# Short-convolution, HGRN2 and mixture-of-experts step for prompt and sample tokens

A Trainium2 kernel in raw Bass, and a series of changes to it. Each change is traced through the code, then its result is given.

The kernel runs one layer step over 256 prompt and 64 sample tokens: a normalised input projection, an HGRN2 recurrence and a short convolution, an output projection, and a routed mixture of 32 experts. The projection units and the recurrence steps are interleaved by the static list `SCHED`, with PSUM banks 0 and 1 alternating for the units. The sync engine streams weights through a ring of 16 slots, the tensor engine multiplies, and ACT, the vector engine and gpsimd copy, scale and normalise the results. The normalised rows `h2f` are split into three bf16 parts in `h2p`, which the expert rounds gather with one-hot matmuls. Each engine has its own instruction stream, and counted semaphores such as `unitOut`, `oMM`, `normed`, `resid`, `partDone` and `h2Parts` order the work between them.

## The inputs

The reference program's inputs, by name, type and shape:

~~~text
x_prompt: float32 [1, 256, 1024]
x_sample: float32 [8, 8, 1024]
state_conv: float32 [1, 8, 2, 512]
state_hgrn: float32 [1, 8, 4, 128, 128]
lb_logits: float32 [2, 512]
norm_mix_w: float32 [1, 1024]
w_in: float32 [1, 1024, 3584]
conv_w: float32 [1, 3, 512]
conv_b: float32 [1, 512]
gnorm_w: float32 [1, 512]
w_out: float32 [1, 1024, 1024]
norm_ffn_w: float32 [1, 1024]
router_w: float32 [1, 1024, 32]
router_b: float32 [1, 32]
w_gate: float32 [1, 32, 1024, 1024]
b_gate: float32 [1, 32, 1024]
w_up: float32 [1, 32, 1024, 1024]
b_up: float32 [1, 32, 1024]
w_down: float32 [1, 32, 1024, 1024]
b_down: float32 [1, 32, 1024]
final_norm_w: float32 [1024]
~~~

## The kernel

This version passes the check below. Parts that the changes do not touch are left out, as marked.

~~~python
import concourse.bass as bass
from concourse import mybir
from contextlib import ExitStack
def hybrid_shortconv_hgrn2_moe_step(nc, A):
    f32, bf16, u8 = mybir.dt.float32, mybir.dt.bfloat16, mybir.dt.uint8
    i32, u32 = mybir.dt.int32, mybir.dt.uint32
    ALU, ACT, AX = mybir.AluOpType, mybir.ActivationFunctionType, mybir.AxisListType
    D = 1024
    KT = D // 128
    NP, NSEQ, LS = 256, 8, 8
    NT = NP + NSEQ * LS
    TOK = [(0, 128), (128, 128), (256, 64)]
    NH = 4
    E = 32
    SLOTS = 64
    ROUNDS = NT // SLOTS
    TOPK = 4
    LIMIT, ALPHA, EPS = 7.0, 1.702, 1e-6
    NLEV = 7
    NR = 16
    W_CHUNK = {"f": (0, 8), "q": (2, 6), "i": (4, 10), "g": (6, 12), "cg": (10, 2), "vc": (12, 4), "bg": (14, 0)}
    L_S0, L_BIAS, L_WOUT, L_EXP = 8, 16, 18, 22
    LPE = 12
    PER_BODY = 4
    BODIES = E // PER_BODY
    NO_RING_SEM = {0, 1, 8, 9}
    def ring_value(L):
        special = (L_S0, L_S0 + 1, L_BIAS, L_BIAS + 1)
        return 16 * sum(1 for q in range(L % NR, L + 1, NR) if q not in special)
    UNITS = ([("f", h) for h in range(NH)] + [("q", h) for h in range(NH)]
             + [("i", c, b) for c in range(2) for b in range(3)] + [("g", h) for h in range(NH)]
             + [("cg", c) for c in range(NH)] + [("vc", c) for c in range(NH)] + [("bg", c) for c in range(NH)])
    UIDX = {u: n for n, u in enumerate(UNITS)}
    STEPS = ([("lev", l, p) for l in range(NLEV + 1) for p in range(2)] + [("cross",)] + [("o", h) for h in range(NH)]
             + [("ss", h) for h in range(NH)] + [("ktok",), ("stp",)] + [("sts", h) for h in range(NH)])
    SCHED = []
    left = list(STEPS)
    for n, u in enumerate(UNITS):
        SCHED.append(u)
        for _ in range(0 if n < 8 else 1 + n % 2):
            if left:
                SCHED.append(left.pop(0))
    SCHED += left
    LGB = [5, 0, 1]
    def load_done(L):
        for kind, (l0, _) in W_CHUNK.items():
            if l0 <= L < l0 + 2:
                return 1 + (UIDX[(kind, L - l0, 2)] if kind == "i" else UIDX[(kind, 2 * (L - l0) + 1)])
    ctx = ExitStack()
    with ctx:
        def sb(name, shape, dt=f32):
            return ctx.enter_context(nc.sbuf_tensor(name, shape, dt))
        def sem(name):
            return ctx.enter_context(nc.semaphore(name))
# ... lines 55 to 59 left out
        R4 = sb("R4", [128, 2632])
        def view(region, at, pattern=None, **kw):
            n = 1
            for v in kw.pop("shape"):
                n *= v
            ap = region[:, at:at + n]
            return ap.rearrange(pattern, **kw) if pattern else ap
# ... lines 67 to 93 left out
        G = view(R4, 1536, "p (b s) -> p b s", shape=(3, 128), b=3)
        oh = view(R4, 1536, "p (b k e) -> p b k e", shape=(3, TOPK, E), b=3, k=TOPK)
        GT = view(R4, 1920, "p (n t) -> p n t", shape=(2, NT), n=2)
# ... lines 97 to 126 left out
        P = sb("P", [128, 3, SLOTS], bf16)
        eh = sb("eh", [128, 2, SLOTS], bf16)
        ps = ctx.enter_context(nc.psum_tensor("ps", [128, 8, 512], f32))
        def banks(a, n, rows, cols):
            return ps[0:rows, a:a + n, 0:cols]
# ... lines 132 to 169 left out
        biasRaw = ring[:, L_BIAS % NR:L_BIAS % NR + 2, :].rearrange("p s n -> p (s n)")
        def slot_k(L, cols):
            return ring[:, L % NR, :].rearrange("p (k n) -> p k n", n=cols)
        def later_blocks(ap, l):
            lead = " ".join("abc"[:len(ap.shape) - 1])
            v = ap.rearrange(f"{lead} (n two t) -> {lead} n two t", two=2, t=1 << (l - 1))
            return v[:, :, 1, :] if len(ap.shape) == 2 else v[:, :, :, 1, :]
        START = 1
        def credit(eng, *sems):
            for s in sems:
                eng.sem_inc(s, START)
        def further_rounds(eng, one_round):
            rounds = eng.value_load(roundsT[0:1, :], min_val=1, max_val=ROUNDS)
            with eng.If(rounds > 1):
                with eng.Fori(1, ROUNDS) as r:
                    with eng.If(rounds > r):
                        one_round(r)
                        eng.nop()
                    with eng.Else():
                        eng.nop()
                eng.nop()
            with eng.Else():
                eng.nop()
        block = ctx.enter_context(nc.Block())
        @block.sync
        def _(sp):
            def load_expert(e, j, s):
                m, c = divmod(j, 4)
                sp.dma_start(ring[:, s, :].rearrange("p (k n) -> p k n", n=D),
                             w_exp[m][e, :, 2 * c:2 * c + 2, :]).then_inc(ringIn[s], 16)
            def load_in(L, col):
                sp.dma_start(slot_k(L, 256), w_in[:, :, 256 * col:256 * col + 256]).then_inc(ringIn[L % NR], 16)
            for b, (t0, n) in enumerate(TOK):
                src = A["x_prompt"][0, t0:t0 + n, :] if b < 2 else A["x_sample"].rearrange("s t d -> (s t) d")
                sp.dma_start(x[0:n, b, :], src).then_inc(xIn[b], 16)
            sp.dma_start(consts[:], A["consts"]).then_inc(constIn, 16)
            for kind in ("f", "q", "i", "g"):
                for j in range(2):
                    load_in(W_CHUNK[kind][0] + j, W_CHUNK[kind][1] + j)
            sp.dma_start(s0, A["state_hgrn"][0].rearrange("b h k v -> k (b h) v")).then_inc(s0In, 16)
            for kind in ("cg", "vc", "bg"):
                for j in range(2):
                    load_in(W_CHUNK[kind][0] + j, W_CHUNK[kind][1] + j)
            sp.wait_ge(projMM, load_done(1))
            for m in range(3):
                for part in range(4):
                    sp.dma_start(biasRaw[32 * part:32 * part + 32, D * m:D * m + D], b_exp[m]).then_inc(biasIn, 16)
            for c in range(4):
                sp.wait_ge(projMM, load_done(L_WOUT + c - NR))
                sp.dma_start(slot_k(L_WOUT + c, D), w_out[:, 2 * c:2 * c + 2, :]).then_inc(ringIn[(L_WOUT + c) % NR], 16)
            for n in range(LPE * PER_BODY):
                L = L_EXP + n
                before = L - NR
                if before in (L_S0, L_S0 + 1):
                    sp.wait_ge(s0Out, 16)
                elif before in (L_BIAS, L_BIAS + 1):
                    sp.wait_ge(biasDone, 1)
                elif before < L_WOUT:
                    sp.wait_ge(projMM, load_done(before))
                elif before < L_EXP:
                    sp.wait_ge(woutMM, 3)
                else:
                    sp.wait_ge(wUsed, n - NR + 1 + START)
                load_expert(n // LPE, n % LPE, L % NR)
            def body(first, it):
                for n in range(LPE * PER_BODY):
                    sp.wait_ge(wUsed, (first + (n - NR + 1)) + it * (LPE * PER_BODY) + START)
                    load_expert(it * PER_BODY + n // LPE, n % LPE, (L_EXP + n) % NR)
            with sp.Fori(1, BODIES) as it:
                body(0, it)
            sp.wait_ge(roundsDone, 1)
            def all_loads(r):
                with sp.Fori(0, BODIES) as it:
                    body(r * (LPE * E), it)
            further_rounds(sp, all_loads)
            yp = A["y_prompt"][0].rearrange("(b p) d -> b p d", p=128)
            for b, (t0, n) in enumerate(TOK):
                sp.wait_ge(finDone, b + 1)
                dst = yp[b] if b < 2 else A["y_sample"].rearrange("s t d -> (s t) d")
                sp.dma_start(dst, yout[0:n, b, :]).then_inc(yOut, 16)
            sp.wait_ge(yOut, 48)
            sp.wait_ge(s0Out, 16)
            sp.wait_ge(stOut, 16)
            sp.wait_ge(tailOut, 32)
        @block.gpsimd
        def _(pool):
            credit(pool, ehDone)
            pool.dma_start(rw[:], A["router_w"][0].rearrange("(k p) e -> p k e", p=128)).then_inc(routerIn, 16)
            pool.dma_start(rb[:], A["router_b"][0].partition_broadcast(128)).then_inc(routerIn, 16)
            for h in range(NH):
                if h == 0:
                    pool.wait_ge(oMM, NH)
                    pool.wait_ge(f8Out, 1)
                if h == 1:
# ... lines 264 to 267 left out
                                   seqMask[0:64, :].unsqueeze(2).broadcast_to([64, 8, 128]), ALU.mult).then_inc(vSelDone, 1)
                pool.tensor_tensor(s0v[:, :, h, :], s0v[:, :, h, :], f8[:, h, :].unsqueeze(2).broadcast_to([128, 8, 128]),
                                   ALU.mult).then_inc(s0Scaled, 1)
            pool.wait_ge(stSOut, NH)
            pool.dma_start(A["new_hgrn_sample"][0].rearrange("b h k v -> k (b h) v"), s0).then_inc(s0Out, 16)
            for n in range(2):
                pool.wait_ge(unitOut[n], len(UNITS) // 2)
            pool.tensor_copy(tail[:, :, 0:2], u[:, :, NP:NP + 2])
            pool.tensor_copy(tail[:, :, 2:18].rearrange("p c (s w) -> p c s w", w=2),
                             u[:, :, NP + 2:].rearrange("p c (s w) -> p c s w", w=10)[:, :, :, 8:10]).then_inc(tailIn, 1)
            pool.wait_ge(woutMM, 3)
            pool.dma_start(fnw, A["final_norm_w"].partition_broadcast(128)).then_inc(fnwIn, 16)
            for b in (1, 2):
                n = TOK[b][1]
                hf = h2f[0:n, b % 2, :]
                pool.wait_ge(partDone, 2 * b + 1)
                pool.wait_ge(normed, b + 1)
                pool.tensor_tensor(hf, hf, h2p[0:n, 0, b, :], ALU.subtract).then_inc(resid, 1)
                pool.wait_ge(partDone, 2 * b + 2)
                pool.wait_ge(resid, b + 1)
                pool.tensor_tensor(h2p[0:n, 2, b, :], hf, h2p[0:n, 1, b, :], ALU.subtract).then_inc(h2Parts, 1)
            def pick(value, par):
                pool.sem_inc(aloneP, 1)
                pool.tensor_copy(eh[:, par, :], expCol[:, value].broadcast_to([128, SLOTS])).then_inc(ehDone, 1)
            pool.wait_ge(tailIn, 1)
            def one_round(r):
                pool.wait_ge(ehDone, r * (E + 1) + START)
                pool.wait_ge(wUsed, r * (LPE * E) + START)
                pick(slice(0, 1), 0)
                with pool.Fori(0, BODIES) as it:
                    for j in range(PER_BODY):
                        pool.wait_ge(wUsed, r * (LPE * E) + (it * (LPE * PER_BODY) + LPE * j) + START)
                        pick(bass.ds(it * PER_BODY + (j + 1), 1), (j + 1) % 2)
# ... lines 301 to 304 left out
        def _(act):
# ... lines 306 to 309 left out
            act.wait_ge(epsOut, 1)
            act.activation(st[:, 22:23], epsT[:], ACT.Sqrt).then_inc(warm, 1)
            for b, (t0, n) in enumerate(TOK):
                act.wait_ge(xIn[b], 16)
                if b:
                    act.wait_ge(ssqDone, b)
                act.activation(junk[0:n], x[0:n, b, :], ACT.Square, accum_out=st[0:n, b:b + 1]).then_inc(ssqDone, 1)
                act.wait_ge(ssqDone, b + 1)
                act.activation(st[0:n, 3 + b:4 + b], st[0:n, b:b + 1], ACT.Sqrt, bias=epsT[0:n, :], scale=1.0 / D)\
# ... lines 319 to 321 left out
            for item in SCHED:
# ... lines 323 to 331 left out
                    act.activation(kS[:, h, :], src, ACT.Sigmoid, scale=-1.0).then_inc(out, 1)
                elif kind == "q":
                    act.activation(q[:, item[1], :], src, ACT.Copy).then_inc(out, 1)
                elif kind == "i":
                    _, c, b = item
                    act.wait_ge(maskOut, 1)
                    act.activation(v[0:TOK[b][1], b, 256 * c:256 * c + 256], ps[0:TOK[b][1], n % 2, 0:256], ACT.Copy)\
                       .then_inc(out, 1)
                elif kind == "g":
                    act.activation(g[:, item[1], :], src, ACT.Sigmoid).then_inc(gSig, 1)
                elif kind == "cg":
                    act.activation(cv[:, item[1], :], src, ACT.Copy).then_inc(out, 1)
                elif kind == "cross":
                    act.wait_ge(levMM, 2 * (NLEV + 1) + 1)
                    act.activation(sc[:, :, 256:384], ps[:, 6, :].rearrange("p (h t) -> p h t", h=4), ACT.Copy)\
                       .then_inc(crossOut, 1)
                elif kind == "o":
                    h = item[1]
                    act.wait_ge(oMM, h + 1)
                    act.activation(sc[:, h, 0:NT], ps[:, 2 + h, 0:NT], ACT.Square).then_inc(oSq, 1)
                elif kind == "ss":
# ... lines 353 to 355 left out
                elif kind == "ktok":
                    act.wait_ge(kTokMM, 1)
                    act.wait_ge(mixDone, NH)
                    act.activation(kTok[:, 0:8, :].rearrange("p n d -> p (n d)"), ps[:, 6:8, :].rearrange("p a n -> p (a n)"),
                                   ACT.Copy)
                    act.activation(kTok[0:64, 8:12, :].rearrange("p n d -> p (n d)"), ps[0:64, 2, :], ACT.Copy).then_inc(kTokOut, 1)
                elif kind == "stp":
                    act.wait_ge(stPMM, 1)
                    act.activation(stP.rearrange("p h d -> p (h d)"), ps[:, 3, :], ACT.Copy).then_inc(stPOut, 1)
            act.wait_ge(stPOut, 1)
            act.dma_start(A["new_hgrn_prompt"][0, 0].rearrange("h k v -> k h v"), stP).then_inc(stOut, 16)
            b3 = bias3.rearrange("p m d -> p (m d)")
            act.wait_ge(biasIn, 16 * 12)
            act.wait_ge(tailIn, 1)
            act.activation(b3, biasRaw[:, 0:3 * D], ACT.Copy).then_inc(biasPart, 1)
            act.wait_ge(biasRest, 1)
            act.activation(b3[64:128], biasRaw[64:128, 0:3 * D], ACT.Copy).then_inc(biasPart, 1)
            act.wait_ge(biasRest, 2)
            act.activation(b3[96:128], biasRaw[96:128, 0:3 * D], ACT.Copy).then_inc(biasDone, 1)
            act.wait_ge(tailMM, 1)
            act.activation(tailT[0:18, :], ps[0:18, 7, :], ACT.Copy).then_inc(tailTOut, 1)
            act.wait_ge(tailTOut, 1)
            act.dma_start(A["new_conv_prompt"][0, 0], tailT[0:2, :]).then_inc(tailOut, 16)
            act.dma_start(A["new_conv_sample"][0].rearrange("b w c -> (b w) c"), tailT[2:18, :]).then_inc(tailOut, 16)
            act.wait_ge(stOut, 16)
            def root2(b):
                t0, n = TOK[b]
                act.wait_ge(x2Done, b + 1)
                if b == 2:
                    act.wait_ge(h2Parts, 1)
                act.activation(h2f[0:n, b % 2, :], x[0:n, b, :], ACT.Square, accum_out=st[0:n, 9 + b:10 + b]).then_inc(ssq2Done, 1)
                act.wait_ge(ssq2Done, b + 1)
                act.activation(st[0:n, 12 + b:13 + b], st[0:n, 9 + b:10 + b], ACT.Sqrt, bias=epsT[0:n, :], scale=1.0 / D)\
                   .then_inc(root2Done, 1)
            def part(b, p):
                n = TOK[b][1]
                act.wait_ge(resid if p else normed, b + 1)
                act.activation(h2p[0:n, p, b, :], h2f[0:n, b % 2, :], ACT.Copy).then_inc(partDone, 1)
            def exps(b):
                act.wait_ge(mxDone, b + 1)
                act.activation(ex[:, b, :], lg[:, b, 0:4], ACT.Exp).then_inc(exDone, 1)
            def bring_table(func, n):
                act.wait_ge(warm, n)
                act.activation(st[:, 22:23], epsT[:], func).then_inc(warm, 1)
            bring_table(ACT.Sqrt, 1)
            root2(0)
            part(0, 0)
            part(0, 1)
            root2(1)
            exps(0)
            part(1, 0)
            part(1, 1)
            bring_table(ACT.Sqrt, 2)
            root2(2)
            exps(1)
            part(2, 0)
            exps(2)
            part(2, 1)
            bring_table(ACT.Sigmoid, 3)
            act.wait_ge(tailOut, 32)
            def one_round(r):
                p0, e0 = r * (E + 1), r * E
                def prefetch(m, scattered, par):
                    act.wait_ge(xgMM, m + 1 + START)
                    act.wait_ge(xgTMM, m + START)
                    act.activation(xgs, ps[:, 3, :], ACT.Copy).then_inc(xgOut, 1)
                    act.wait_ge(gtMM, m + 1 + START)
                    act.wait_ge(scatMM, scattered + START)
                    act.activation(GT[:, par, :], ps[:, 5, 0:NT], ACT.Copy).then_inc(gtOut, 1)
                prefetch(p0, e0 * 3, 0)
                with act.Fori(0, BODIES) as it:
                    for j in range(PER_BODY):
# ... lines 428 to 434 left out
                        act.wait_ge(wUsed, e * LPE + START)
                        act.activation(hidT, ps[:, 4, :], ACT.Copy).then_inc(hidTOut, 1)
                        act.wait_ge(wUsed, e * LPE + LPE + START)
                        act.wait_ge(scatMM, e * 3 + 3 + START)
                        act.activation(ysb, ps[:, 2, :], ACT.Copy).then_inc(yEvac, 1)
            one_round(0)
            act.wait_ge(roundsDone, 1)
            further_rounds(act, one_round)
            bring_table(ACT.Sqrt, 4)
            for b, (t0, n) in enumerate(TOK):
                act.wait_ge(moeDone, b + 1)
                if b:
                    act.wait_ge(finSq, b)
                act.activation(junk2[0:n], x[0:n, b, :], ACT.Square, accum_out=st[0:n, b:b + 1]).then_inc(finSq, 1)
                act.wait_ge(finSq, b + 1)
                act.activation(st[0:n, 3 + b:4 + b], st[0:n, b:b + 1], ACT.Sqrt, bias=epsT[0:n, :], scale=1.0 / D)\
                   .then_inc(finRoot, 1)
        @block.vector
        def _(dve):
            count = {}
            def did(ins, s=step):
                ins.then_inc(s, 1)
                count[s.name] = count.get(s.name, 0) + 1
                return s, count[s.name]
            def need(*done):
                for s, n in done:
                    dve.wait_ge(s, n)
            credit(dve, posShift, prep, prepG, aDone, uDone, tDone, hidDone, xgTOut, accDone)
            TT, TS, STT = dve.tensor_tensor, dve.tensor_scalar, dve.scalar_tensor_tensor
            did(dve.memset(epsT[:], EPS), epsOut)
            did(dve.memset(u[:, :, 0:2], 0.0))
            did(dve.memset(comb[:], 0.0))
            did(dve.memset(posm[:], 0.0))
            did(dve.memset(lg[:], 0.0))
            did(dve.memset(mif[:], 0.0))
            dve.wait_ge(constIn, 16)
            did(dve.tensor_copy(trib[:], tri))
            did(dve.tensor_copy(onesb[:], ones))
            for b, (t0, n) in enumerate(TOK):
                dve.wait_ge(rootDone, b + 1)
                need(did(dve.reciprocal(st[0:n, 6 + b:7 + b], st[0:n, 3 + b:4 + b])))
                TS(rowScale[0:n, b, :], ident[0:n, :], st[0:n, 6 + b:7 + b], None, ALU.mult).then_inc(scaleDone, 1)
            dve.wait_ge(parMM, 1)
            need(did(dve.tensor_copy(par[:], ps[:, 0, 0:44]), parOut))
            LB, CW, CB, GN, NM, NF = 0, 8, 20, 24, 28, 36
# ... lines 480 to 488 left out
                                ps[:, 1, 0:64].rearrange("p (c s w) -> p c s w", c=4, w=2)), histOut)
            dve.wait_ge(expDone, 1)
            need(did(TT(lbW[:, 3, :], lbW[:, 1, :], lbW[:, 2, :], ALU.add)))
            need(did(dve.reciprocal(lbW[:, 4, :], lbW[:, 3, :])))
            need(did(TT(lb[:], lbW[:, 1, :], lbW[:, 4, :], ALU.mult)))
            need(did(TS(oml[:], lb[:], -1.0, 1.0, ALU.mult, ALU.add)))
            dve.wait_ge(maskInSem, 16)
            did(dve.tensor_copy(levMask[:], maskIn), maskOut)
            dve.wait_ge(routerIn, 32)
            did(TT(rw[:], rw[:], par[:, NF:NF + 8].unsqueeze(2).broadcast_to([128, 8, E]), ALU.mult))
            pairs = lambda ap, p: ap[:, 2 * p:2 * p + 2, :]
            fk, gk = {}, {}
            fp = {}
            for item in SCHED:
# ... lines 503 to 506 left out
                if kind == "f":
                    h = item[1]
                    dve.wait_ge(unitOut[n % 2], n // 2 + 1)
                    did(TS(fdec[:, h, :], fdec[:, h, :], oml[:, h:h + 1], lb[:, h:h + 1], ALU.mult, ALU.add))
                    fk[h] = did(TS(kS[:, h, :], kS[:, h, :], oml[:, h:h + 1], None, ALU.mult), kScaled)
# ... lines 512 to 515 left out
                elif kind == "vc":
                    c = item[1]
                    m = UIDX[("cg", c)]
                    dve.wait_ge(unitOut[m % 2], m // 2 + 1)
                    dve.wait_ge(projMM, n + 1)
                    us = u[:, c, NP + 2:].rearrange("p (s w) -> p s w", w=10)
                    did(TT(u[:, c, 2:NP + 2], src[:, 0:NP], cv[:, c, 0:NP], ALU.mult))
                    TT(us[:, :, 2:10], src[:, NP:NT].rearrange("p (s w) -> p s w", w=8),
                       cv[:, c, NP:NT].rearrange("p (s w) -> p s w", w=8), ALU.mult).then_inc(unitOut[n % 2], 1)
                elif kind == "bg":
                    c = item[1]
                    m = UIDX[("vc", c)]
                    dve.wait_ge(unitOut[m % 2], m // 2 + 1)
                    us = u[:, c, NP + 2:].rearrange("p (s w) -> p s w", w=10)
                    cp, cs = cv[:, c, 0:NP], cv[:, c, NP:NT].rearrange("p (s w) -> p s w", w=8)
# ... lines 531 to 595 left out
            b3 = bias3.rearrange("p m d -> p (m d)")
            TT(biasRaw[64:128, 0:3 * D], biasRaw[64:128, 0:3 * D], b3[64:128], ALU.subtract).then_inc(biasRest, 1)
            dve.wait_ge(biasPart, 2)
            dve.wait_ge(biasRest, 1)
            TT(biasRaw[96:128, 0:3 * D], biasRaw[96:128, 0:3 * D], b3[96:128], ALU.subtract).then_inc(biasRest, 1)
            WB = [0, 2, 4]
            def add_mixer(b):
                t0, n = TOK[b]
                dve.wait_ge(woutMM, b + 1)
                if b < 2:
                    TT(x[0:n, b, :], x[0:n, b, :], ps[0:n, WB[b]:WB[b] + 2, :].rearrange("p a n -> p (a n)"), ALU.add)\
                        .then_inc(x2Done, 1)
                else:
                    did(TT(x[0:n, b, 0:512], x[0:n, b, 0:512], ps[0:n, WB[b], :], ALU.add))
                    TT(x[0:n, b, 512:1024], x[0:n, b, 512:1024], ps[64:64 + n, WB[b], :], ALU.add).then_inc(x2Done, 1)
            def norm_rows(b):
                t0, n = TOK[b]
                dve.wait_ge(x2TMM, b + 1)
                if b:
                    dve.wait_ge(lgMM, b)
                dve.tensor_copy(x2T[:, :, 0:n], ps[:, 6:8, :].rearrange("p a (k t) -> p (a k) t", t=128)[:, :, 0:n])\
                    .then_inc(x2TOut, 1)
                dve.wait_ge(root2Done, b + 1)
                need(did(dve.reciprocal(st[0:n, 15 + b:16 + b], st[0:n, 12 + b:13 + b])))
                dve.wait_ge(x2Done, b + 1)
                TS(h2f[0:n, b % 2, :], x[0:n, b, :], st[0:n, 15 + b:16 + b], None, ALU.mult).then_inc(normed, 1)
            def remainders():
                hf = h2f[:, 0, :]
                dve.wait_ge(partDone, 1)
                dve.wait_ge(normed, 1)
                TT(hf, hf, h2p[:, 0, 0, :], ALU.subtract).then_inc(resid, 1)
                dve.wait_ge(partDone, 2)
                dve.wait_ge(resid, 1)
                did(TT(h2p[:, 2, 0, :], hf, h2p[:, 1, 0, :], ALU.subtract), h2Parts)
            def choose(b):
                n = TOK[b][1]
                four = [128, TOPK, E]
                dve.wait_ge(lgMM, b + 1)
                need(did(STT(lg[0:n, b, :], ps[0:n, LGB[b], E * b:E * b + E], st[0:n, 15 + b:16 + b], rb[0:n, :], ALU.mult, ALU.add)))
                need(did(dve.max(mx[0:n, b, :], lg[0:n, b, :])))
                need(did(dve.max_index(mi[0:n, b, :], mx[0:n, b, :], lg[0:n, b, :])))
                did(TS(lg[0:n, b, 0:4], mx[0:n, b, 0:4], mx[0:n, b, 0:1], None, ALU.subtract), mxDone)
                need(did(dve.tensor_copy(mif[0:n, b, :], mi[0:n, b, :])))
                need(did(TT(oh[:, b], expId.unsqueeze(1).broadcast_to(four), mif[:, b, 0:4].unsqueeze(2).broadcast_to(four),
                            ALU.is_equal)))
                dve.tensor_reduce(sel[0:n, b, :], oh[0:n, b].rearrange("p k e -> p e k"), AX.X, ALU.max).then_inc(selDone, 1)
            def weigh(b0, b1):
                nb = b1 - b0
                dve.wait_ge(exDone, b1)
                e_, s_, o_ = ex[:, b0:b1, :], st[:, 18 + b0:18 + b1], oh[:, b0:b1]
                need(did(dve.tensor_reduce(s_, e_, AX.X, ALU.add)))
                need(did(dve.reciprocal(s_, s_)))
                need(did(TT(e_, e_, s_.unsqueeze(2).broadcast_to([128, nb, 4]), ALU.mult)))
                need(did(TT(o_, o_, e_.unsqueeze(3).broadcast_to([128, nb, TOPK, E]), ALU.mult)))
                need(did(dve.tensor_reduce(comb[:, b0:b1, 0:E], o_.rearrange("p b k e -> p b e k"), AX.X, ALU.add)))
            add_mixer(0)
            norm_rows(0)
            remainders()
            add_mixer(1)
            choose(0)
            weigh(0, 1)
            norm_rows(1)
            add_mixer(2)
            norm_rows(2)
            choose(1)
            choose(2)
            for b, (t0, n) in enumerate(TOK):
                dve.wait_ge(posMM, 3)
                dve.wait_ge(selDone, b + 1)
                did(STT(posm[0:n, b, 0:E], ps[0:n, 5, 128 + E * b:128 + E * b + E], 1.0, sel[0:n, b, :], ALU.add, ALU.mult), posOut)
            dve.wait_ge(posOut, 3)
            dve.wait_ge(stOut, 16)
            dve.wait_ge(tailOut, 32)
            def count_rounds():
                need(did(dve.tensor_reduce(cmax[0:1, :], ps[0:1, 5, 256:256 + E], AX.X, ALU.max)))
                need(did(TS(st[0:1, 0:8], roundStart[0:1, :], cmax[0:1, 0:1], None, ALU.is_lt)))
                need(did(dve.tensor_reduce(cmax[0:1, :], st[0:1, 0:8], AX.X, ALU.add)))
                did(dve.tensor_copy(roundsT[0:1, :], cmax[0:1, :]), roundsDone)
            def one_round(r):
                p0, e0 = r * (E + 1), r * E
                def prepare(m, col):
                    dve.wait_ge(xgMM, m + START)
                    for b, (t0, n) in enumerate(TOK):
                        ins = TS(P[0:n, b, :], iota2[0:n, 0:SLOTS], posm[0:n, b, col], None, ALU.is_equal)
                    ins.then_inc(prep, 1)
                    if isinstance(r, int) and isinstance(m, int):
                        weigh(1, 3)
                    dve.wait_ge(gtMM, m + START)
                    for b, (t0, n) in enumerate(TOK):
                        ins = TS(G[0:n, b, :], iota2[0:n, :], posm[0:n, b, col], comb[0:n, b, col], ALU.is_equal, ALU.mult)
                    ins.then_inc(prepG, 1)
                def gathered(m):
                    dve.wait_ge(xgTMM, m + 1 + START)
                    TT(xgT.rearrange("p (c a s) -> p c a s", c=4, a=2),
                       ps[:, 3, :].rearrange("p (c a s) -> p c a s", c=4, a=2),
                       par[:, NF:NF + 8].rearrange("p (a c) -> p c a", a=2).unsqueeze(3).broadcast_to([128, 4, 2, SLOTS]),
                       ALU.mult).then_inc(xgTOut, 1)
                def add_rows(e):
                    for b, (t0, n) in enumerate(TOK):
                        dve.wait_ge(scatMM, e * 3 + (b + 1) + START)
                        dve.wait_ge(accDone, e * 3 + b + START)
                        TT(x[0:n, b, :], x[0:n, b, :], ps[0:n, 6:8, :].rearrange("p a n -> p (a n)"), ALU.add)\
                            .then_inc(accDone, 1)
# ... lines 699 to 731 left out
            further_rounds(dve, one_round)
            dve.wait_ge(fnwIn, 16)
            def final_scale(b):
                n = TOK[b][1]
                dve.wait_ge(finRoot, b + 1)
                need(did(dve.reciprocal(st[0:n, 6 + b:7 + b], st[0:n, 3 + b:4 + b])))
                STT(yout[0:n, b, :], x[0:n, b, :], st[0:n, 6 + b:7 + b], fnw[0:n], ALU.mult, ALU.mult).then_inc(finDone, 1)
            for b, (t0, n) in enumerate(TOK):
                dve.wait_ge(lastMM, b + 1)
                TT(x[0:n, b, :], x[0:n, b, :], ps[0:n, 2 * b:2 * b + 2, :].rearrange("p a n -> p (a n)"), ALU.add).then_inc(moeDone, 1)
                if b:
                    final_scale(b - 1)
# ... lines 744 to 746 left out
        def _(pe):
            MM, TR = pe.matmul, pe.transpose
            credit(pe, wUsed, xgMM, gtMM, xgTMM, hidTMM, scatMM)
            pe.wait_ge(constIn, 16)
            pe.wait_ge(parIn, 16)
            TR(ps[:, 0, 0:44], parRows[:], ident[0:44, 0:44]).then_inc(parMM, 1)
# ... lines 753 to 758 left out
            pe.wait_ge(histIn, 16)
            for c in range(4):
                ins = TR(ps[:, 1, 16 * c:16 * c + 16], histRows[0:16, 128 * c:128 * c + 128], ident[0:16, 0:16])
            ins.then_inc(histMM, 1)
            pe.wait_ge(hTOut, 3)
            pe.wait_ge(histOut, 1)
            for item in SCHED:
                kind = item[0]
                if item in UIDX:
                    n = UIDX[item]
                    l0 = W_CHUNK[kind][0]
                    if n >= 2:
                        pe.wait_ge(unitOut[n % 2], n // 2)
                    if kind == "i":
                        _, c, b = item
                        t0, nt = TOK[b]
                        L = l0 + c
                        pe.wait_ge(ringIn[L % NR], ring_value(L))
                        for k in range(KT):
                            ins = MM(ps[0:nt, n % 2, 0:256], hT[:, k, t0:t0 + nt], slot_k(L, 256)[:, k, :],
                                     start=(k == 0), stop=(k == KT - 1))
                    else:
                        L, half = l0 + item[1] // 2, item[1] % 2
                        pe.wait_ge(ringIn[L % NR], ring_value(L))
                        for k in range(KT):
                            ins = MM(ps[:, n % 2, 0:NT], slot_k(L, 256)[:, k, 128 * half:128 * half + 128], hT[:, k, :],
                                     start=(k == 0), stop=(k == KT - 1))
                    ins.then_inc(projMM, 1)
                elif kind == "lev":
                    _, l, p = item
                    if l == 0:
                        for kk in ("f", "q"):
                            for h in (2 * p, 2 * p + 1):
                                m = UIDX[(kk, h)]
                                pe.wait_ge(unitOut[m % 2], m // 2 + 1)
                        pe.wait_ge(kScaled, 2 * p + 2)
                    else:
# ... lines 796 to 811 left out
                elif kind == "o":
# ... lines 813 to 816 left out
                    o = ps[:, 2 + h, :]
                    hv = slice(128 * h, 128 * h + 128)
                    MM(o[:, 0:128], v[:, 0, hv], sc[:, h, 0:128], start=True, stop=False, skip_group_check=True)
                    MM(o[:, 128:256], v[:, 0, hv], sc[:, h, 256:384], start=False, stop=False, skip_group_check=True)
                    MM(o[:, 128:256], v[:, 1, hv], sc[:, h, 128:256], start=False, stop=False, skip_group_check=True)
                    MM(o[:, NP:NT], v[0:64, 2, hv], sc[0:64, h, 384:448], start=False, stop=False, skip_group_check=True)
                    for s in range(NSEQ):
                        t = NP + LS * s
                        ins = MM(o[:, t:t + LS], s0v[:, s, h, :], qP[:, h, t:t + LS], start=False, stop=True, skip_group_check=True)
                    ins.then_inc(oMM, 1)
                elif kind == "ss":
                    h = item[1]
                    pe.wait_ge(oSq, h + 1)
                    if h >= 2:
                        pe.wait_ge(oRoot, h - 1)
                    MM(ps[:, 6 + h % 2, 0:NT], ones, sc[:, h, 0:NT], start=True, stop=True).then_inc(ssMM, 1)
                elif kind == "ktok":
                    pe.wait_ge(oRoot, NH)
                    pe.wait_ge(levOut, 2 * (NLEV + 1) + 1)
                    pe.wait_ge(mixDone, 1)
# ... lines 837 to 843 left out
                elif kind == "stp":
                    pe.wait_ge(kTokOut, 1)
                    pe.wait_ge(mixDone, NH)
                    for h in range(NH):
                        for b in range(2):
# ... lines 849 to 860 left out
            def tails():
                pe.wait_ge(tailIn, 1)
                for c in range(4):
                    ins = TR(ps[0:18, 7, 128 * c:128 * c + 128], tail[:, c, :], ident)
                ins.then_inc(tailMM, 1)
            def wout(b, k_tiles):
                t0, n = TOK[b]
                for k in k_tiles:
                    L = L_WOUT + k // 2
                    w = slot_k(L, D)[:, k % 2, :]
                    if b == 0 and k % 2 == 0:
                        pe.wait_ge(ringIn[L % NR], ring_value(L))
                    for half in range(2):
                        dst = ps[0:n, 2 * b + half, :] if b < 2 else ps[64 * half:64 * half + 64, 4, :]
                        ins = MM(dst, mixT[:, k, t0:t0 + n], w[:, 512 * half:512 * half + 512], start=(k == 0), stop=(k == KT - 1))
                if k == KT - 1:
                    ins.then_inc(woutMM, 1)
            def turn_x2(b):
                t0, n = TOK[b]
                pe.wait_ge(x2Done, b + 1)
                if b:
                    pe.wait_ge(x2TOut, b)
                else:
                    pe.wait_ge(tailTOut, 1)
                for k in range(KT):
                    ins = TR(ps[:, 6 + k // 4, 128 * (k % 4):128 * (k % 4) + n], x[0:n, b, 128 * k:128 * k + 128], ident[0:n, 0:n])
                ins.then_inc(x2TMM, 1)
            def logits(b):
                t0, n = TOK[b]
                pe.wait_ge(x2TOut, b + 1)
                for k in range(KT):
                    ins = MM(ps[0:n, LGB[b], E * b:E * b + E], x2T[:, k, 0:n], rw[:, k, :], start=(k == 0), stop=(k == KT - 1))
                ins.then_inc(lgMM, 1)
            def positions(b):
                t0, n = TOK[b]
                pe.wait_ge(selDone, b + 1)
                for a in range(b):
                    MM(ps[0:n, 5, 128 + E * b:128 + E * b + E], onesb[:, 0:n], sel[:, a, :], start=(a == 0), stop=False)
                ins = MM(ps[0:n, 5, 128 + E * b:128 + E * b + E], trib[0:n, 0:n], sel[0:n, b, :], start=(b == 0), stop=True)
                if b == 2:
                    for a, (_, na) in enumerate(TOK):
                        ins = MM(ps[:, 5, 256:256 + E], onesb[0:na, :], sel[0:na, a, :], start=(a == 0), stop=(a == 2))
                ins.then_inc(posMM, 1)
            pe.wait_ge(mixDone, NH)
            pe.wait_ge(unitOut[0], len(UNITS) // 2)
            pe.wait_ge(unitOut[1], len(UNITS) // 2)
            wout(0, range(KT))
            tails()
            pe.wait_ge(stPOut, 1)
            wout(1, range(KT // 2))
            turn_x2(0)
            wout(1, range(KT // 2, KT))
            logits(0)
            pe.wait_ge(stSOut, NH)
            wout(2, range(KT // 2))
            turn_x2(1)
# ... lines 917 to 920 left out
            for b in range(3):
                positions(b)
            pe.wait_ge(h2Parts, 1)
            pe.wait_ge(biasDone, 1)
            def one_round(r):
                p0, e0 = r * (E + 1), r * E
                def gather(m):
                    pe.wait_ge(prep, m + 1 + START)
                    pe.wait_ge(xgTOut, m + START)
                    for b, (t0, n) in enumerate(TOK):
                        if b:
                            pe.wait_ge(h2Parts, b + 1)
                        for part in range(3):
                            for half in range(2):
                                ins = MM(ps[64 * half:64 * half + 64, 3, :], P[0:n, b, :],
                                         h2p[0:n, part, b, 512 * half:512 * half + 512],
                                         start=(b == 0 and part == 0), stop=(b == 2 and part == 2))
                    ins.then_inc(xgMM, 1)
                def turn_gates(m):
                    pe.wait_ge(roundsDone, 1)
                    pe.wait_ge(prepG, m + 1 + START)
                    pe.wait_ge(gtOut, m + START)
                    for b, (t0, n) in enumerate(TOK):
                        ins = TR(ps[:, 5, t0:t0 + n], G[0:n, b, :], ident[0:n, 0:n])
                    ins.then_inc(gtMM, 1)
                def turn(m):
                    pe.wait_ge(xgOut, m + 1 + START)
                    for c in range(4):
                        ins = TR(ps[:, 3, 128 * c:128 * c + 128], xgs[:, 128 * c:128 * c + 128], ident)
                    ins.then_inc(xgTMM, 1)
                def scatter(b, e, par):
                    t0, n = TOK[b]
                    pe.wait_ge(accDone, e * 3 + b + START)
                    if n == 64:
                        pe.sem_inc(aloneT, 1)
                    for half in range(2):
                        ins = MM(ps[0:n, 6 + half, :], GT[64 * half:64 * half + 64, par, t0:t0 + n],
                                 ysb[64 * half:64 * half + 64, :], start=True, stop=True)
                    ins.then_inc(scatMM, 1)
# ... lines 960 to 986 left out
                        def scatter_before(b, e=e, m0=m0, j=j):
                            if b == 0:
                                pe.wait_ge(yEvac, e + START)
                                pe.wait_ge(gtOut, m0 + START)
                            scatter(b, e, (j + 1) % 2)
# ... lines 992 to 1021 left out
_IN = ["x_prompt", "x_sample", "state_conv", "state_hgrn", "w_in", "w_out", "router_w", "router_b", "w_gate", "b_gate",
       "w_up", "b_up", "w_down", "b_down", "final_norm_w"]
_ROWS = ["lb_logits", "conv_w", "conv_b", "gnorm_w", "norm_mix_w", "norm_ffn_w"]
_OUT = [("y_prompt", (1, 256, 1024)), ("y_sample", (8, 8, 1024)), ("new_conv_prompt", (1, 1, 2, 512)),
        ("new_hgrn_prompt", (1, 1, 4, 128, 128)), ("new_conv_sample", (1, 8, 2, 512)),
        ("new_hgrn_sample", (1, 8, 4, 128, 128))]
def _constants():
    import numpy as np
    p = np.arange(128)
    slots = np.tile(np.arange(1, 65), 2)
    pick = (p[:, None] % 32 == np.arange(34)[None]) & (p[:, None] // 32 != 1)
    parts = [np.eye(128), p[:, None] < p[None], np.ones((128, 128)), np.broadcast_to(slots, (128, 128)), pick,
             np.broadcast_to(64 * np.arange(8), (128, 8)), p[:, None] // 8 == np.arange(8)[None],
             np.broadcast_to(np.arange(32), (128, 32))]
    consts = np.ascontiguousarray(np.concatenate([a.astype(np.float32) for a in parts], axis=1))
    s, t = p[:, None], p[None]
    lev = [(s // (2 * n) == t // (2 * n)) & (s // n % 2 == 0) & (t // n % 2 == 1) for n in (1, 2, 4, 8, 16, 32, 64)]
    return consts, np.ascontiguousarray(np.stack(lev, axis=1).astype(np.float32))
def kernel(**inputs):
# ... lines 1041 to 1047 left out
    aps = {n: nc.dram_tensor("in_" + n, a.shape, mybir.dt.from_np(a.dtype), kind="ExternalInput").ap()
           for n, a in arrays.items()}
    for n, shape in _OUT:
        aps[n] = nc.dram_tensor(n, shape, mybir.dt.float32, kind="ExternalOutput").ap()
# ... lines 1052 to 1055 left out
~~~

## The check

Each version is built for the chip and then run in the instruction-level simulator with its race detector on. The run must end, and the outputs must be finite and agree with the reference within bounds. A version can fail by a data race (a PSUM bank conflict among them), a semaphore race, a deadlock, NaN or inf, wrong values, a read of memory that it has not written, or a refusal by the build. The simulator fills memory that was never written with NaN and refuses most reads of bytes that still belong to an earlier tile.

## Change 1, to the kernel above

~~~diff
--- before.py
+++ after.py
@@ -275,8 +275,6 @@
             pool.tensor_copy(tail[:, :, 0:2], u[:, :, NP:NP + 2])
             pool.tensor_copy(tail[:, :, 2:18].rearrange("p c (s w) -> p c s w", w=2),
                              u[:, :, NP + 2:].rearrange("p c (s w) -> p c s w", w=10)[:, :, :, 8:10]).then_inc(tailIn, 1)
-            pool.wait_ge(woutMM, 3)
-            pool.dma_start(fnw, A["final_norm_w"].partition_broadcast(128)).then_inc(fnwIn, 16)
             for b in (1, 2):
                 n = TOK[b][1]
                 hf = h2f[0:n, b % 2, :]
@@ -286,6 +284,8 @@
                 pool.wait_ge(partDone, 2 * b + 2)
                 pool.wait_ge(resid, b + 1)
                 pool.tensor_tensor(h2p[0:n, 2, b, :], hf, h2p[0:n, 1, b, :], ALU.subtract).then_inc(h2Parts, 1)
+            pool.wait_ge(woutMM, 3)
+            pool.dma_start(fnw, A["final_norm_w"].partition_broadcast(128)).then_inc(fnwIn, 16)
             def pick(value, par):
                 pool.sem_inc(aloneP, 1)
                 pool.tensor_copy(eh[:, par, :], expCol[:, value].broadcast_to([128, SLOTS])).then_inc(ehDone, 1)
@@ -404,9 +404,9 @@
             root2(1)
             exps(0)
             part(1, 0)
-            part(1, 1)
             bring_table(ACT.Sqrt, 2)
             root2(2)
+            part(1, 1)
             exps(1)
             part(2, 0)
             exps(2)
@@ -656,8 +656,8 @@
             weigh(0, 1)
             norm_rows(1)
             add_mixer(2)
+            choose(1)
             norm_rows(2)
-            choose(1)
             choose(2)
             for b, (t0, n) in enumerate(TOK):
                 dve.wait_ge(posMM, 3)
@@ -762,7 +762,8 @@
             ins.then_inc(histMM, 1)
             pe.wait_ge(hTOut, 3)
             pe.wait_ge(histOut, 1)
-            for item in SCHED:
+            beside = None
+            for at, item in enumerate(SCHED):
                 kind = item[0]
                 if item in UIDX:
                     n = UIDX[item]
@@ -781,8 +782,11 @@
                         L, half = l0 + item[1] // 2, item[1] % 2
                         pe.wait_ge(ringIn[L % NR], ring_value(L))
                         for k in range(KT):
+                            if beside:
+                                beside(k)
                             ins = MM(ps[:, n % 2, 0:NT], slot_k(L, 256)[:, k, 128 * half:128 * half + 128], hT[:, k, :],
                                      start=(k == 0), stop=(k == KT - 1))
+                        beside = None
                     ins.then_inc(projMM, 1)
                 elif kind == "lev":
                     _, l, p = item
@@ -820,10 +824,16 @@
                     MM(o[:, 128:256], v[:, 0, hv], sc[:, h, 256:384], start=False, stop=False, skip_group_check=True)
                     MM(o[:, 128:256], v[:, 1, hv], sc[:, h, 128:256], start=False, stop=False, skip_group_check=True)
                     MM(o[:, NP:NT], v[0:64, 2, hv], sc[0:64, h, 384:448], start=False, stop=False, skip_group_check=True)
-                    for s in range(NSEQ):
+                    def state_part(s, h=h, o=o):
                         t = NP + LS * s
                         ins = MM(o[:, t:t + LS], s0v[:, s, h, :], qP[:, h, t:t + LS], start=False, stop=True, skip_group_check=True)
-                    ins.then_inc(oMM, 1)
+                        if s == NSEQ - 1:
+                            ins.then_inc(oMM, 1)
+                    if at + 1 < len(SCHED) and SCHED[at + 1] in UIDX:
+                        beside = state_part
+                    else:
+                        for s in range(NSEQ):
+                            state_part(s)
                 elif kind == "ss":
                     h = item[1]
                     pe.wait_ge(oSq, h + 1)
~~~

The change moves the fnw load, part(1, 1) and choose(1) to later or earlier points on their engines, and lets the tensor engine interleave the state_part matmuls with the next projection unit. Two things are to be checked: whether every deferred state_part matmul and its oMM increment is issued before any wait needing it, and whether the new orders of part(1, 1), root2(2), choose(1) and norm_rows(2) form no circular wait.

From head 0 on, `SCHED` runs `("o", 0)`, `("cg", 2)`, `("o", 1)`, `("cg", 3)`, `("o", 2)`, `("o", 3)`, `("vc", 0)`. Heads 0, 1 and 3 are deferred into units 20, 21 and 22, none of kind `i`, whose 8 passes issue all 8 parts. These units first wait for the copies of units 18, 19 and 20; the last stands on ACT behind `oMM` 1, issued within unit 20. The first `ss`, which needs `oSq`, follows unit 22. By the Trainium skill's PSUM page, a unit's `start` clears bits in its own bank, 0 or 1; the parts add in bank `2 + h`.

`part(1, 1)` needs `resid` 2, which gpsimd adds after `partDone` 3 (`part(1, 0)`) and `normed` 2 (`norm_rows(1)`). `root2(2)` needs `h2Parts` 1 from `remainders` and `x2Done` 3 from `add_mixer(2)`, both ahead of `choose(1)`. `choose(1)` waits for `lgMM` 2, which `norm_rows(2)` awaits before its first instruction. `norm_rows(2)` needs `root2Done` 3, now ahead of `part(1, 1)`. The `fnw` load keeps its `woutMM` wait. No wait points back.

Verdict: it passes the check.

Result: the version passed the check.

## Change 2, to the kernel above

~~~diff
--- before.py
+++ after.py
@@ -281,10 +281,10 @@
                 n = TOK[b][1]
                 hf = h2f[0:n, b % 2, :]
                 pool.wait_ge(partDone, 2 * b + 1)
-                pool.wait_ge(normed, b + 1)
+                pool.wait_ge(resid, 2 * b + 1)
                 pool.tensor_tensor(hf, hf, h2p[0:n, 0, b, :], ALU.subtract).then_inc(resid, 1)
                 pool.wait_ge(partDone, 2 * b + 2)
-                pool.wait_ge(resid, b + 1)
+                pool.wait_ge(resid, 2 * b + 2)
                 pool.tensor_tensor(h2p[0:n, 2, b, :], hf, h2p[0:n, 1, b, :], ALU.subtract).then_inc(h2Parts, 1)
             def pick(value, par):
                 pool.sem_inc(aloneP, 1)
~~~

The change makes the gpsimd loop over blocks 1 and 2 wait on resid at 2 * b + 1 and 2 * b + 2, where it waited on normed and resid at b + 1. Two things are to be checked: whether the h2f rows from norm_rows are complete before the first subtraction reads them, and whether the increments of resid reach each of these counts.

`norm_rows(1)` writes `h2f` and increments `normed`. On ACT, `part(1, 0)` waits for `normed` 2 and gives `partDone` its third increment. gpsimd still waits for `partDone` 3 ahead of its first subtraction of block 1, so the rows are written before it reads them. The first place holds.

`resid` gets one increment from `remainders`, for block 0, and one from the first subtraction of each pass of the gpsimd loop; `norm_rows` adds to `normed`. At `b` = 1 the new wait asks for 3 while the count is 1. The further increments are the loop's own and stand behind this wait, so gpsimd blocks itself.

The other engines follow. On ACT, `part(1, 1)` waits for `resid` 2 ahead of `root2(2)`, so `root2Done` stays at 2. On the vector engine `norm_rows(2)` waits for 3, and `choose(1)` behind it never gives `selDone` its second count, which the tensor engine awaits in `positions(1)`. The count of `resid` stays at 1, a deadlock.

Verdict: it deadlocks.

Result: the version deadlocked.

~~~text
DeadlockException: Deadlock detected!
simulate(): machine quiescent with 26 timeline(s) still parked — deadlock:
  core 0 I-125: parked on SemWait { wait: SyncWait { sync_type: semaphore, id: 146, ant_name: Some("w_used"), wait_mode: sem_ge_imm, wait_value: Some(2), wait_reg: None }, receive_overhead_ns: 0 }
  core 0 I-1311: parked on SemWait { wait: SyncWait { sync_type: semaphore, id: 186, ant_name: Some("resid"), wait_mode: sem_ge_imm, wait_value: Some(2), wait_reg: None }, receive_overhead_ns: 8 }
  core 0 I-1313: parked on DeviceAcquire { device: Engine { engine: Activation, component: WAIT_STAGE }, role: OTHER, parts: DeviceParts { mask: 65535, mode: 0 } }
  core 0 I-1315: parked on DeviceAcquire { device: Engine { engine: Activation, component: WAIT_STAGE }, role: OTHER, parts: DeviceParts { mask: 65535, mode: 0 } }
[cut]
~~~

## Change 3, to the kernel above

~~~diff
--- before.py
+++ after.py
@@ -389,7 +389,7 @@
                    .then_inc(root2Done, 1)
             def part(b, p):
                 n = TOK[b][1]
-                act.wait_ge(resid if p else normed, b + 1)
+                act.wait_ge(resid, 2 * b + p + 1)
                 act.activation(h2p[0:n, p, b, :], h2f[0:n, b % 2, :], ACT.Copy).then_inc(partDone, 1)
             def exps(b):
                 act.wait_ge(mxDone, b + 1)
~~~

The change makes part wait on resid at 2 * b + p + 1 for both values of p, where it waited on normed or resid at b + 1. Two things are to be checked: whether resid can reach each count without an increment that itself waits on the partDone of that part, and whether each count implies that norm_rows or the subtraction has written h2f.

On ACT, `part(0, 0)` now waits for `resid` 1. The first increment of `resid` comes from the subtraction in `remainders`, which opens with `dve.wait_ge(partDone, 1)`, a count that `part(0, 0)` itself raises. gpsimd's increments stand behind `pool.wait_ge(woutMM, 3)` and `partDone` 3. The first place breaks at count 1.

The circle closes as follows. ACT holds at `resid` 1 with 0. The vector engine holds at `partDone` 1 with 0, so `add_mixer(1)` behind it leaves `x2Done` at 1. The tensor engine has finished block 0 and both halves of block 1, so `woutMM` is 2; `wout(2, range(KT // 2))` stops short of `KT - 1` and adds nothing, and `turn_x2(1)` waits for `x2Done` 2. gpsimd holds at `woutMM` 3, ahead of its subtractions.

The second place is a fault as well: `norm_rows` raises `normed`, so `resid` 1 would mean that the subtraction had already replaced the rows `part(0, 0)` copies. The stall comes before any such copy.

Verdict: it deadlocks.

Result: the version deadlocked.

~~~text
DeadlockException: Deadlock detected!
simulate(): machine quiescent with 16 timeline(s) still parked — deadlock:
  Core 0: PL waits for PE, PE waits for DVE, DVE waits for ACT, ACT waits for PL.
  The program has branches, so an instruction said to be still to come may never run.
  Core 0: PL is stuck at I-988 (DMACopy, kernel.py:279): wout_mm (Sem142) is 2 and m
~~~

## Change 4, on top of change 1

~~~diff
--- before.py
+++ after.py
@@ -28,9 +28,10 @@
         special = (L_S0, L_S0 + 1, L_BIAS, L_BIAS + 1)
         return 16 * sum(1 for q in range(L % NR, L + 1, NR) if q not in special)
     UNITS = ([("f", h) for h in range(NH)] + [("q", h) for h in range(NH)]
-             + [("i", c, b) for c in range(2) for b in range(3)] + [("g", h) for h in range(NH)]
+             + [("i", c, b) for c in range(2) for b in range(2)] + [("i", 0, 2)] + [("g", h) for h in range(NH)]
              + [("cg", c) for c in range(NH)] + [("vc", c) for c in range(NH)] + [("bg", c) for c in range(NH)])
     UIDX = {u: n for n, u in enumerate(UNITS)}
+    UNITS_OF = [(len(UNITS) + 1) // 2, len(UNITS) // 2]
     STEPS = ([("lev", l, p) for l in range(NLEV + 1) for p in range(2)] + [("cross",)] + [("o", h) for h in range(NH)]
              + [("ss", h) for h in range(NH)] + [("ktok",), ("stp",)] + [("sts", h) for h in range(NH)])
     SCHED = []
@@ -45,7 +46,7 @@
     def load_done(L):
         for kind, (l0, _) in W_CHUNK.items():
             if l0 <= L < l0 + 2:
-                return 1 + (UIDX[(kind, L - l0, 2)] if kind == "i" else UIDX[(kind, 2 * (L - l0) + 1)])
+                return 1 + (UIDX[(kind, 0, 2)] if kind == "i" else UIDX[(kind, 2 * (L - l0) + 1)])
     ctx = ExitStack()
     with ctx:
         def sb(name, shape, dt=f32):
@@ -199,10 +200,10 @@
                              w_exp[m][e, :, 2 * c:2 * c + 2, :]).then_inc(ringIn[s], 16)
             def load_in(L, col):
                 sp.dma_start(slot_k(L, 256), w_in[:, :, 256 * col:256 * col + 256]).then_inc(ringIn[L % NR], 16)
+            sp.dma_start(consts[:], A["consts"]).then_inc(constIn, 16)
             for b, (t0, n) in enumerate(TOK):
                 src = A["x_prompt"][0, t0:t0 + n, :] if b < 2 else A["x_sample"].rearrange("s t d -> (s t) d")
                 sp.dma_start(x[0:n, b, :], src).then_inc(xIn[b], 16)
-            sp.dma_start(consts[:], A["consts"]).then_inc(constIn, 16)
             for kind in ("f", "q", "i", "g"):
                 for j in range(2):
                     load_in(W_CHUNK[kind][0] + j, W_CHUNK[kind][1] + j)
@@ -275,17 +276,15 @@
             pool.tensor_copy(tail[:, :, 0:2], u[:, :, NP:NP + 2])
             pool.tensor_copy(tail[:, :, 2:18].rearrange("p c (s w) -> p c s w", w=2),
                              u[:, :, NP + 2:].rearrange("p c (s w) -> p c s w", w=10)[:, :, :, 8:10]).then_inc(tailIn, 1)
-            for b in (1, 2):
-                n = TOK[b][1]
-                hf = h2f[0:n, b % 2, :]
-                pool.wait_ge(partDone, 2 * b + 1)
-                pool.wait_ge(normed, b + 1)
-                pool.tensor_tensor(hf, hf, h2p[0:n, 0, b, :], ALU.subtract).then_inc(resid, 1)
-                pool.wait_ge(partDone, 2 * b + 2)
-                pool.wait_ge(resid, b + 1)
-                pool.tensor_tensor(h2p[0:n, 2, b, :], hf, h2p[0:n, 1, b, :], ALU.subtract).then_inc(h2Parts, 1)
             pool.wait_ge(woutMM, 3)
             pool.dma_start(fnw, A["final_norm_w"].partition_broadcast(128)).then_inc(fnwIn, 16)
+            hf2 = h2f[0:64, 0, :]
+            pool.wait_ge(partDone, 5)
+            pool.wait_ge(resid, 5)
+            pool.tensor_tensor(hf2, hf2, h2p[0:64, 0, 2, :], ALU.subtract).then_inc(resid, 1)
+            pool.wait_ge(partDone, 6)
+            pool.wait_ge(resid, 6)
+            pool.tensor_tensor(h2p[0:64, 2, 2, :], hf2, h2p[0:64, 1, 2, :], ALU.subtract).then_inc(h2Parts, 1)
             def pick(value, par):
                 pool.sem_inc(aloneP, 1)
                 pool.tensor_copy(eh[:, par, :], expCol[:, value].broadcast_to([128, SLOTS])).then_inc(ehDone, 1)
@@ -468,8 +467,6 @@
             did(dve.memset(lg[:], 0.0))
             did(dve.memset(mif[:], 0.0))
             dve.wait_ge(constIn, 16)
-            did(dve.tensor_copy(trib[:], tri))
-            did(dve.tensor_copy(onesb[:], ones))
             for b, (t0, n) in enumerate(TOK):
                 dve.wait_ge(rootDone, b + 1)
                 need(did(dve.reciprocal(st[0:n, 6 + b:7 + b], st[0:n, 3 + b:4 + b])))
@@ -492,6 +489,8 @@
             need(did(dve.reciprocal(lbW[:, 4, :], lbW[:, 3, :])))
             need(did(TT(lb[:], lbW[:, 1, :], lbW[:, 4, :], ALU.mult)))
             need(did(TS(oml[:], lb[:], -1.0, 1.0, ALU.mult, ALU.add)))
+            did(dve.tensor_copy(trib[:], tri))
+            did(dve.tensor_copy(onesb[:], ones))
             dve.wait_ge(maskInSem, 16)
             did(dve.tensor_copy(levMask[:], maskIn), maskOut)
             dve.wait_ge(routerIn, 32)
@@ -776,8 +775,13 @@
                         L = l0 + c
                         pe.wait_ge(ringIn[L % NR], ring_value(L))
                         for k in range(KT):
-                            ins = MM(ps[0:nt, n % 2, 0:256], hT[:, k, t0:t0 + nt], slot_k(L, 256)[:, k, :],
-                                     start=(k == 0), stop=(k == KT - 1))
+                            if b < 2:
+                                ins = MM(ps[:, n % 2, 0:256], hT[:, k, t0:t0 + nt], slot_k(L, 256)[:, k, :],
+                                         start=(k == 0), stop=(k == KT - 1))
+                            else:
+                                for half in range(2):
+                                    ins = MM(ps[64 * half:64 * half + 64, n % 2, 0:256], hT[:, k, t0:t0 + nt],
+                                             slot_k(l0 + half, 256)[:, k, :], start=(k == 0), stop=(k == KT - 1))
                     else:
                         L, half = l0 + item[1] // 2, item[1] % 2
                         pe.wait_ge(ringIn[L % NR], ring_value(L))
@@ -912,8 +916,8 @@
                         ins = MM(ps[:, 5, 256:256 + E], onesb[0:na, :], sel[0:na, a, :], start=(a == 0), stop=(a == 2))
                 ins.then_inc(posMM, 1)
             pe.wait_ge(mixDone, NH)
-            pe.wait_ge(unitOut[0], len(UNITS) // 2)
-            pe.wait_ge(unitOut[1], len(UNITS) // 2)
+            pe.wait_ge(unitOut[0], UNITS_OF[0])
+            pe.wait_ge(unitOut[1], UNITS_OF[1])
             wout(0, range(KT))
             tails()
             pe.wait_ge(stPOut, 1)
~~~

The change stacks both column halves of the sample block's "i" projection in one unit, leaves gpsimd only block 2's remainders with resid counts 5 and 6, and reorders some loads and copies. Two things are to be checked: whether both halves in ps reach v[0:64, 2, 0:512], and whether the increments of resid reach 5 and block 1's h2p remainder is written.

For the item `("i", 0, 2)` the tensor engine puts columns 0:256 in `ps[0:64, n % 2, 0:256]` and columns 256:512 in partitions 64:128 of the same bank. The ACT copy is untouched: with `c` = 0 and `b` = 2 it moves `ps[0:TOK[b][1], n % 2, 0:256]`, 64 rows, into `v[0:64, 2, 0:256]`. The item `("i", 1, 2)`, which filled `v[0:64, 2, 256:512]`, has left `UNITS`, so that half of the bank is never copied.

Heads 0 and 1 read columns 0:256. Head 3 has `hv` = 384:512, and the matmul of `("o", 3)` reads `v[0:64, 2, hv]`, which nothing has filled. The first place breaks there.

The second place is also faulty. `norm_rows` still raises `normed`, `remainders` brings `resid` to 1, and gpsimd's one increment stands behind `resid` 5; block 1's third part has lost its writer. That stall lies later: the tensor engine passes every `o` step before `wout`, and `add_mixer(0)`, ahead of `remainders`, waits for `woutMM` 1. The unwritten read is met first.

Verdict: it reads memory that it has not written, or goes out of bounds.

Result: the version read memory that it had not written, or went out of bounds.

~~~text
RuntimeError: Attempt to read data for sbuf tensor R3 (id: 10) accessed memory that's uninitialized
~~~
